# A change to a kernel

A Trainium2 kernel in raw Bass. Each change is traced through the code before it is run; then its result is given, and at the end why.

## The inputs

From the reference program:

~~~python
D_MODEL = 2048
BATCH = 1
SEQ = 512
DEPTH = 2
DEC_BATCH = 1
DEC_SEQ = 32
PAST_LEN = 256
CHUNK = 64
QBLOCK = 128
HEAD_DIM = 128
GROUP_W = D_MODEL // 4
H_FOX = GROUP_W // HEAD_DIM
H_BAND = GROUP_W // HEAD_DIM
H_SWA_Q = GROUP_W // HEAD_DIM
H_SWA_KV = H_SWA_Q // 2
H_MEM = 4
MEM_HD = GROUP_W // H_MEM
N_MEM = 256
BAND_PREV = 8
BAND_CTX = BAND_PREV * CHUNK
SWA_WINDOW = 128
SWA_PREV = SWA_WINDOW // CHUNK
REL_CLIP = 128
ROPE_THETA = 10000.0
LN_EPS = 1e-5
FORGET_BIAS_INIT = 3.0
NEG_INF = -1e30
ALPHA = (2 * DEPTH) ** 0.25
BETA = (8 * DEPTH) ** -0.25
FOX_W = H_FOX * HEAD_DIM
BAND_W = H_BAND * HEAD_DIM
SWA_Q_W = H_SWA_Q * HEAD_DIM
SWA_KV_W = H_SWA_KV * HEAD_DIM
MEM_W = H_MEM * MEM_HD
IN_SIZES = (FOX_W, FOX_W, FOX_W, H_FOX, BAND_W, BAND_W, BAND_W, SWA_Q_W, SWA_KV_W, SWA_KV_W, MEM_W, D_MODEL)
IN_TOTAL = sum(IN_SIZES)
kernel_name = 'hybrid_streaming_encoder_step'
~~~

The reference program's inputs, by name, type and shape:

~~~text
x_prompt: float32 [1, 512, 2048]
x_sample: float32 [1, 32, 2048]
cache_fox_k: float32 [2, 1, 256, 4, 128]
cache_fox_v: float32 [2, 1, 256, 4, 128]
cache_fox_logf: float32 [2, 1, 256, 4]
cache_band_k: float32 [2, 1, 256, 4, 128]
cache_band_v: float32 [2, 1, 256, 4, 128]
cache_swa_k: float32 [2, 1, 128, 2, 128]
cache_swa_v: float32 [2, 1, 128, 2, 128]
cache_mem_k: float32 [2, 1, 256, 4, 128]
cache_mem_v: float32 [2, 1, 256, 4, 128]
mem_prompt: float32 [1, 256, 2048]
ln_in_g: float32 [2048]
ln_in_b: float32 [2048]
w_in: float32 [2, 2048, 6660]
b_f: float32 [2, 4]
rel_bias: float32 [2, 4, 257]
sinks: float32 [2, 4]
w_mem_kv: float32 [2, 2048, 1024]
w_out: float32 [2, 2048, 2048]
ln_g: float32 [2, 2048]
ln_b: float32 [2, 2048]
~~~

## The kernel

This version passes the check below. Parts that the changes do not touch are left out, as marked.

~~~python
from contextlib import ExitStack
from itertools import count
import concourse.bass as bass
from concourse import mybir
ALU = mybir.AluOpType
ACT = mybir.ActivationFunctionType
F32 = mybir.dt.float32
F32R = mybir.dt.float32r
AX_X = mybir.AxisListType.X
P = 128
DM = 2048
KC = DM // P
SEQ, DEC, PAST = 512, 32, 256
TOK = SEQ + DEC
HALF = TOK // 2
DEPTH = 2
NMEM = 256
HD = 128
GH = 4
HEADS = 4 * GH
ALPHA = (2 * DEPTH) ** 0.25
EPS = 1e-5
SCALE = HD ** -0.5
NEG = -1e30
RELW = SEQ + P
TILES = [(i * P, P) for i in range(SEQ // P)] + [(SEQ, DEC)]
NT = len(TILES)
# ... lines 28 to 44 left out
        self.at = [sum(w + 1 for w in self.width[:i]) for i in range(NT)]
        self.order = [i for _, _, i in place]
CAUSAL = [list(range(i + 1)) for i in range(4)]
FOX = Group(CAUSAL, 2, DEC, [(1, 0, 2), (1, 384, 0), (2, 0, 1), (0, 0, 3), (3, 0, 4)])
BAND = Group(CAUSAL, 2, DEC, [(1, 0, 2), (1, 384, 0), (2, 0, 1), (0, 0, 3), (3, 0, 4)])
SWA = Group([[0], [0, 1], [1, 2], [2, 3]], 1, DEC, [(0, 0, 1), (0, 256, 2), (1, 0, 3), (1, 256, 0), (2, 0, 4)], sink=True)
# ... lines 51 to 63 stand in the diff
def own(eng, *values):
    out = []
    for v in values:
        if isinstance(v, int):
            out.append(v)
            continue
        reg = eng.alloc_register(f"held{next(REGISTER_NUMBER)}")
        eng.reg_mov(reg, v)
        out.append(eng.snap(reg, min_val=0, max_val=v.max_val))
    return out
# ... lines 74 to 79 stand in the diff
    def start(self, base):
        self.base, self.k = own(self.eng, base)[0], 0
    def step(self, ins):
        ins.then_inc(self.sem, 1)
        self.k += 1
    def wait(self):
        self.eng.wait_ge(self.sem, self.base + self.k)
    def link(self, ins):
        self.step(ins)
        self.wait()
def encoder_step(nc, wt, wff, bff, x_t, mem_t, fox_k, fox_v, fox_logf, band_k, band_v, swa_k, swa_v, mem_k, mem_v,
                 rel_pad, sinks, ln_gt, ln_bt, ident_d, causal_d, swa_mask_d, cos_d, sin_d,
                 y_o, fk_o, fv_o, fl_o, bk_o, bv_o, sk_o, sv_o, mk_o, mv_o):
    with ExitStack() as ctx:
        top = [nc.sbuf_base]
        top[0] += -top[0] % 64
        def sb_at(name, shape, off, dt=F32):
            return nc.alloc_sbuf_tensor_at(name, shape, dt, offset=off)
        def sb(name, shape, dt=F32):
            size = 4
            for s in shape[1:]:
                size *= s
            off = top[0]
            top[0] += size + -size % 64
            return sb_at(name, shape, off, dt)
        def sem(name):
            return ctx.enter_context(nc.semaphore(name))
# ... lines 107 to 118 stand in the diff
        MTH = sb("MTH", [P, KC, NMEM], F32R)
        MTR = sb_at("MTR", [P, KC, NMEM], top[0])
        MTL = sb("MTL", [P, KC, NMEM], F32R)
        arena_end, top[0] = top[0], arena
        KT = sb("KT", [P, TOK])
        QT = sb("QT", [P, TOK])
        VT = sb("VT", [P, TOK])
        ES = sb("ES", [P, TOK])
        GA = sb("GA", [P, TOK])
        V = sb("V", [P, NT, HD])
        S = sb("S", [P, SW])
        PT = sb("PT", [P, PTW])
        KTC = sb("KTC", [P, PAST])
        VC = sb("VC", [P, 2, HD])
# ... lines 133 to 135 left out
        top[0] = arena_end
# ... lines 137 to 139 left out
        ident = sb("ident", [P, P])
        causal = sb("causal", [P, P])
        swam = sb("swam", [P, 2 * P])
        cos = sb("cos", [P, TOK])
        sin = sb("sin", [P, TOK])
        snk = sb("snk", [P, DEPTH * GH])
        gT = sb("gT", [P, (DEPTH + 1) * KC])
        bT = sb("bT", [P, (DEPTH + 1) * KC])
        bF = sb("bF", [GH, DEPTH])
        WFR = sb("WFR", [P, DEPTH * KC, GH])
        WFF = sb("WFF", [P, KC, 2 * GH], F32R)
        CL = sb("CL", [GH, DEPTH * PAST])
        nmx = sb("nmx", [P, 8])
# ... lines 153 to 158 stand in the diff
                                    SPL[:, 4, PAST:2 * PAST])
        SUM1, SUM2, SHIFT, SQ = LNB[:, 0, :], LNB[:, 1, :], LNB[:, 2, :], [LNB[:, 3, :], LNB[:, 4, :]]
# ... lines 161 to 173 stand in the diff
        ld_vc = sem("ld_vc")
        ld_km = sem("ld_km")
        ld_vm = sem("ld_vm")
# ... lines 177 to 182 left out
        o_x = sem("o_x")
        o_fl = sem("o_fl")
        o_rows = sem("o_rows")
        o_y = sem("o_y")
        hi = sem("hi")
# ... lines 188 to 193 stand in the diff
        sh = sem("sh")
        zero = sem("zero")
        cen = sem("cen")
        sqr = sem("sqr")
        sm1 = sem("sm1")
        sm2 = sem("sm2")
        st = sem("st")
        m2 = sem("m2")
# ... lines 202 to 205 left out
        n2 = sem("n2")
        nx = sem("nx")
        to = sem("to")
        tf = sem("tf")
        xh = sem("xh")
        xl = sem("xl")
        ffh = sem("ffh")
        ffl = sem("ffl")
# ... lines 214 to 227 left out
        ve = sem("ve")
# ... lines 229 to 241 left out
        c_dl = sem("c_dl")
        c_df = sem("c_df")
        c_da = sem("c_da")
        c_db = sem("c_db")
        c_dc = sem("c_dc")
# ... lines 247 to 261 stand in the diff
            held, = own(eng, count)
            eng.wait_ge(s_one, 1)
            eng.wait_ge(sem, held)
# ... lines 265 to 284 stand in the diff
            sp.dma_start(WFR[:, :, :], wff).then_inc(s_const, 16)
            sp.dma_start(CL[:, :], fox_logf).then_inc(s_const, 16)
            def load_weights(first, last, tile, row):
                with sp.Fori(first, last) as m:
                    nc.cur_bb.disable_value_cache()
                    for s in range(2):
                        sp.wait_ge(lo, m * 2 + (tile + s - 1))
                        sp.dma_start(WR[:, s, :, :], wt[m * 2 + (row + s)]).then_inc(raw[s], 16)
# ... lines 293 to 296 left out
            sp.wait_ge(o_x, 16 * NG * (2 * DEPTH + 1))
        @block.tensor
        def _(pe):
            def gemm_half(n, s, hf, free):
# ... lines 301 to 303 left out
                for k in range(KC):
                    for i, (w, x) in enumerate(((WH, XH), (WL, XH), (WH, XL))):
                        mm = pe.matmul(GB[:, 2 * s + hf, 0:HALF], w[:, s, k, :],
                                       x[:, k, hf * HALF:(hf + 1) * HALF],
                                       start=(k == 0 and i == 0), stop=(k == KC - 1 and i == 2))
                if hf == 1:
                    mm.then_inc(zd, 1)
                return mm
            def out_tile(n, s, hf, free, split=None, middle=None):
                pe.wait_ge(lo, n + 1)
                pe.wait_ge(zf[s], free)
                for k in range(KC):
# ... lines 316 to 319 left out
                    for i, (w, x) in enumerate(((WH, XH), (WL, XH), (WH, XL))):
                        mm = pe.matmul(GB[:, 2 * s + hf, 0:HALF], w[:, s, k, :], x[:, k, half(hf)],
                                       start=(k == 0 and i == 0), stop=(k == KC - 1 and i == 2))
                mm.then_inc(zd, 1)
            def gemm(n, m, j, hf=None):
                for h in (range(2) if hf is None else [hf]):
                    mm = gemm_half(n + j, j % 2, h, m + j // 2)
                return mm
            def scores(g, u, fl=None):
                if g is FOX:
                    pe.wait_ge(flr, fl)
                for j, (b, col, i) in enumerate(g.place):
                    t0, r = TILES[i]
# ... lines 333 to 371 left out
            def mix(g, u, kl, vu=None, dm=None):
# ... lines 373 to 389 left out
                if g.own:
                    mm = pe.matmul(AB[:, 2, 0:DEC], V[0:DEC, 4, :], PT[0:DEC, 10 * P + 2 * DEC:10 * P + 3 * DEC],
# ... lines 392 to 407 left out
            def pair(n, m, u, kl, vu, dm, last):
# ... lines 409 to 443 left out
                mm = gemm(n, m, 9, 0)
                if last:
                    mm.then_inc(zh, 1)
                gemm(n, m, 9, 1)
            def mean_of_first(cols, banks):
                for b, c in zip(banks, cols):
# ... lines 450 to 490 stand in the diff
                        pe.wait_ge(tf, l * GH + max(f, 1))
                        pe.wait_ge(zf[i % 2], l * (LT // 2) + i // 2 + 2)
                        if f == 0:
                            pe.wait_ge(s_const, 16 * N_CONST)
                        for c in range(2):
                            mm = pe.transpose(GB[:, 1 + 2 * (f % 2), P * c:P * (c + 1)],
                                              MT[:, i % 2, P * c:P * (c + 1)], ident[:, :])
                        mm.then_inc(to, 1)
# ... lines 499 to 509 left out
                for h in range(2):
# ... lines 511 to 513 left out
                    def first_mean():
                        pe.wait_ge(zf[0], m + 1)
                        mean_of_first([half(h)], [h])
# ... lines 517 to 524 left out
        def _(act):
            chain = Chain(act, c_al)
            def w_hi(n, s, m):
                act.wait_ge(raw[s], 16 * m)
                act.copy(WH[:, s, :, :], WR[:, s, :, :]).then_inc(hi, 1)
# ... lines 530 to 533 left out
            def exps(g, u, kl=None):
                for j, i in enumerate(g.order):
# ... lines 536 to 538 left out
                    act.activation(s, s, ACT.Exp, bias=nmx[0:r, i:i + 1],
                                   accum_out=esum[0:r, i:i + 1]).then_inc(ex, 1)
            def take_v(vu):
                act.wait_ge(vt, vu + 1)
                act.copy(V[:, 0:4, :], AB[:, 3, :].rearrange("p (b d) -> p b d", b=4)).then_inc(ve, 1)
            def take_o(u, c):
                act.wait_ge(pv, 2 * u + 3)
                act.copy(OY[:, c, 0:SEQ], AB[:, 3, :]).then_inc(oe, 1)
# ... lines 547 to 583 left out
            def pair(n, m, u, vu, kl, dm, j, l):
# ... lines 585 to 597 left out
                act.mul(split2(QH), z2(0), SCALE).then_inc(qh, 1)
# ... lines 599 to 603 left out
                act.mul(split2(QH), z2(1), SCALE).then_inc(qh, 1)
# ... lines 605 to 632 left out
            def mem_load():
                for p in range(NQ):
                    cs = slice(p * KC // NQ, (p + 1) * KC // NQ)
                    act.dma_start(MTR[:, cs, :], mem_t[:, cs, :]).then_inc(ld_mem[p], 16)
            def mem_hi(r):
                for p in range(NQ):
                    cs = slice(p * KC // NQ, (p + 1) * KC // NQ)
                    act.wait_ge(ld_mem[p], 16 * (r + 1))
# ... lines 641 to 667 stand in the diff
                    act.wait_ge(nx, rnd * KC + c + 1)
                if split:
                    act.copy(XH[:, c, cols], OY[:, c, cols]).then_inc(xh, 1)
                if c % GC == GC - 1:
                    cs = slice(g * GC, (g + 1) * GC)
                    act.dma_start(y_o[cs, :, cols].rearrange("c p t -> p c t"), OY[:, cs, cols]).then_inc(o_x, 16)
            def mem_done(l, j):
# ... lines 675 to 682 left out
                        act.wait_ge(to, l * GH + j - 2 - GH + 1)
                act.copy(MT[:, s, :], GB[:, 2 * s, 0:NMEM]).then_inc(zf[s], 1)
# ... lines 685 to 715 stand in the diff
                    with act.Fori(0, GH) as h:
                        nc.cur_bb.disable_value_cache()
                        head(g, h * HEAD_TILES + (l * LT + first), h * 2 + (l * (LT // 2) + first // 2 + 1),
                             h + (l * HEADS + GH * gi), h + (l * V_UNITS + GH * gi), h + (l * K_LOADS + GH * gi),
                             h + GH * gi, l + 1 if g is FOX else None)
                for j in range(PAIRS):
                    pair(l * LT + C0 + j * PAIR_TILES, l * (LT // 2) + C0 // 2 + j * (PAIR_TILES // 2) + 1,
                         l * HEADS + 2 * GH + j * 4, l * V_UNITS + 2 * GH + j, l * K_LOADS + 2 * GH + j * 3,
                         l * GH + 2 * j, j, l)
# ... lines 725 to 731 stand in the diff
                        tile_done(n + c - c % 2, m + c // 2, c % 2, ahead=r < DEPTH or h == 0 or c < KC - 2)
                        if c == 0:
                            take_shift(rnd, [h], half(h))
# ... lines 735 to 759 left out
        def _(dve):
            chain = Chain(dve, c_dl)
            def w_lo(n, s):
                dve.wait_ge(hi, n + 1)
                dve.tensor_tensor(WL[:, s, :, :], WR[:, s, :, :], WH[:, s, :, :].bitcast(F32),
                                  ALU.subtract).then_inc(lo, 1)
            def soft_in(g, u, l=None, j=None, k=0):
# ... lines 767 to 770 left out
                for b, col, i in g.place:
                    t0, r = TILES[i]
                    w, at = g.width[i], g.at[i]
                    dve.wait_ge(sc[b], (l * 2 * GH + (GH if g is BAND else 0) + j if b == 3 else u) + 1)
                    src, dst = AB[0:r, b, col:col + w], S[0:r, at:at + w]
                    def add(c0, c1, bias, ):
# ... lines 777 to 940 left out
            def mem_lo(r):
                for p in range(NQ):
                    cs = slice(p * KC // NQ, (p + 1) * KC // NQ)
                    dve.wait_ge(m_hi, NQ * r + p + 1)
                    dve.tensor_tensor(MTL[:, cs, :], MTR[:, cs, :], MTH[:, cs, :].bitcast(F32), ALU.subtract) \
                        .then_inc(m_lo, 1)
            def centre(c, cols):
                dve.tensor_tensor(OY[:, c, cols], OY[:, c, cols], SHIFT[:, cols], ALU.subtract).then_inc(cen, 1)
            def add_up(rnd, c, cols):
                dve.wait_ge(cen, c + (rnd * KC + 1))
                dve.wait_ge(sm1, c + (rnd * KC + 1))
                dve.tensor_tensor(SUM1[:, cols], SUM1[:, cols], OY[:, c, cols], ALU.add).then_inc(sm1, 1)
            def add_squares(rnd, c, s, cols):
                dve.wait_ge(sqr, c + (rnd * KC + 1))
# ... lines 955 to 967 stand in the diff
                chain.link(dve.scalar_tensor_tensor(SCR[:, cols], RSTD[:, cols], -0.5, VE[:, cols], ALU.mult, ALU.mult))
                chain.link(dve.tensor_tensor(SCR[:, cols], SCR[:, cols], RSTD[:, cols], ALU.mult))
                chain.link(dve.scalar_tensor_tensor(RSTD[:, cols], SCR[:, cols], 1.5, RSTD[:, cols], ALU.add, ALU.mult))
                dve.scalar_tensor_tensor(nmr, mean, -1.0, inv, ALU.mult, ALU.mult).then_inc(bs, 1)
            def across(row, cols):
# ... lines 973 to 993 stand in the diff
                dve.sem_inc(released, count)
            dve.memset(one[:, :], 1.0)
# ... lines 996 to 1033 stand in the diff
                        take_turned(l, i - GH)
                chain = chains["ff"]
                dve.wait_ge(ffd, l + 1)
                bf = bF[:, l:l + 1]
                chain.link(dve.tensor_scalar(split2(LF), AB[0:GH, 0:2, 0:HALF], bf, None, ALU.add))
                dve.scalar_tensor_tensor(T1, LF, -1.0, LF, ALU.mult, ALU.max).then_inc(ffa, 1)
                dve.wait_ge(ffe, l + 1)
                dve.scalar_tensor_tensor(LF, LF, 0.0, T1, ALU.min, ALU.subtract).then_inc(flr, 1)
# ... lines 1042 to 1047 left out
                dve.tensor_tensor_scan(NR[:, SEQ + PAST:], unit.broadcast_to([GH, DEC]), LF[:, SEQ:TOK],
                                       NR[:, SEQ + PAST - 1:SEQ + PAST], ALU.mult, ALU.subtract).then_inc(ncr, 1)
                chain = heads_chain
                for gi, (g, first, key, csem) in enumerate(((FOX, A0, "fox", c_da), (BAND, B0, "band", c_db))):
                    with dve.Fori(0, GH) as h:
                        nc.cur_bb.disable_value_cache()
                        chain.sem = csem
# ... lines 1055 to 1059 left out
                chain = chains["pair"]
                for j in range(PAIRS):
                    pair(l * LT + C0 + j * PAIR_TILES, l * (LT // 2) + C0 // 2 + j * (PAIR_TILES // 2) + 1,
                         l * HEADS + 2 * GH + j * 4, l * V_UNITS + 2 * GH + j, l * K_LOADS + 2 * GH + j * 3, l, j)
                chain = chains["ln"]
                r = l + 1
                dve.wait_ge(gd, HEADS * (l + 1) + 1)
# ... lines 1067 to 1073 stand in the diff
                        dve.scalar_tensor_tensor(OY[:, c, cols], XR[:, s, cols], ALPHA, GB[:, 2 * s + h, 0:HALF],
                                                 ALU.mult, ALU.add).then_inc(zf[s], 1)
# ... lines 1076 to 1082 stand in the diff
                        add_up(rnd, c, cols)
                    if h == 1:
                        rstd(r, 0)
# ... lines 1086 to 1102 left out
                    elif r < DEPTH:
                        x_lo(r, 0, NG - 1)
            rstd(DEPTH, 1)
            for g in range(NG):
# ... lines 1107 to 1133 stand in the diff
                pool.dma_start(nc_rows, NR).then_inc(o_rows, 16)
                pool.wait_ge(o_rows, 16 * (l + 1))
# ... lines 1136 to 1138 left out
                pool.wait_ge(o_x, 16 * NG * (2 * l + 1))
                for s in range(2):
                    pool.dma_start(XR[:, s, 0:HALF], y_o[s, :, 0:HALF]).then_inc(ld_xr[s], 16)
                for gi, (g, first) in enumerate(((FOX, A0), (BAND, B0))):
                    with pool.Fori(0, GH) as h:
# ... lines 1144 to 1150 left out
                        if g is BAND:
                            pool.wait_ge(s_toep, 16 * DEPTH)
                        if g is FOX:
                            pool.dma_start(BI[:, :], nc_rows[h].partition_broadcast(P)).then_inc(ld_bias, 16)
                        else:
                            pool.dma_start(BI[:, 0:SEQ], toep[h + l * GH]).then_inc(ld_bias, 16)
                        pool.dma_start(VC[:, :, :], vc[l, h]).then_inc(ld_vc, 16)
                        wait_apart(pool, ld_bias, h * 16 + 16 * (l * 2 * GH + GH * gi + 1))
                        if g is FOX:
# ... lines 1160 to 1163 left out
                            pool.tensor_tensor(BD[0:DEC, SEQ:TOK], BI[0:DEC, SEQ + PAST:], causal[0:DEC, 0:DEC],
                                               ALU.add).then_inc(bdr, 1)
                        else:
                            pool.memset(BI[0:P // 2, SEQ - P // 2:SEQ], NEG).then_inc(bmr, 1)
# ... lines 1168 to 1171 left out
                with pool.Fori(0, PAIRS) as j:
# ... lines 1173 to 1179 left out
                    pool.dma_start(sk_o[l, j], KT[:, TOK - P - DEC:TOK]).then_inc(o_k, 16)
                    wait_apart(pool, zf[0], m + 2)
                    pool.dma_start(sv_o[l, j], VT[:, TOK - P - DEC:TOK]).then_inc(o_v, 16)
# ... lines 1183 to 1190 left out
                for h in range(2):
                    def load_residual(c, s):
                        pool.wait_ge(zf[s], l * (LT // 2) + (O0 + h * KC) // 2 + c // 2 + 1)
                        pool.dma_start(XR[:, s, half(h)], y_o[c, :, half(h)]).then_inc(ld_xr[s], 16)
# ... lines 1195 to 1201 left out
def kernel(**inputs):
# ... lines 1203 to 1207 left out
    def cols(w, c, n=P):
        return w[:, c:c + n].reshape(KC, P, n).transpose(1, 0, 2)
    fq, fk, fv, ff = 0, 512, 1024, 1536
# ... lines 1211 to 1235 left out
    x_all = np.concatenate([a["x_prompt"][0], a["x_sample"][0]], 0)
# ... lines 1237 to 1239 left out
    half = HD // 2
    inv = (10000.0 ** (-np.arange(half) / half)).astype(f32)
    ang = inv[:, None] * pos[None, :]
    cos = np.concatenate([np.cos(ang), np.cos(ang)], 0)
    sin = np.concatenate([-np.sin(ang), np.sin(ang)], 0)
    r = np.arange(P)
    causal = np.where(r[None, :] <= r[:, None], 0.0, NEG)
    ahead = np.arange(2 * P)[None, :] // 64 - r[:, None] // 64
    swa = np.where((ahead >= 0) & (ahead <= 2), 0.0, NEG)
    arrays = {
# ... lines 1250 to 1256 stand in the diff
        "band_k": keys(a["cache_band_k"]), "band_v": values(a["cache_band_v"]),
        "swa_k": keys(a["cache_swa_k"]), "swa_v": values(a["cache_swa_v"]).reshape(DEPTH, PAIRS, P, HD),
        "mem_k": keys(a["cache_mem_k"]), "mem_v": values(a["cache_mem_v"]),
        "rel_pad": np.pad(a["rel_bias"], ((0, 0), (0, 0), (SEQ + P - 257, 0)), mode="edge"),
        "sinks": a["sinks"].reshape(1, -1)[0],
# ... lines 1262 to 1290 left out
~~~

## The check

Each version is built for the chip and then run in the instruction-level simulator with its race detector on. The run must end, and the outputs must be finite and agree with the reference within bounds. A version can fail by a data race, a semaphore race, a deadlock, NaN or inf, wrong values, a read of memory that it has not written, or a refusal by the build. The simulator fills memory that was never written with NaN and refuses most reads of bytes that still belong to an earlier tile. The race detector takes semaphore waits and drains, with what follows from them, as order. Queue order serves between TensorE's matmuls and transposes, except in the row-tile case below; on another engine it does not order a compute instruction's write after an earlier compute instruction's read, whatever the distance. It also counts as data races, when nothing orders them, two engines on one PSUM bank and 32-partition quadrant, reads included; two matmuls from different row tiles of one tiling mode into one bank and quadrant; and two Pool instructions in which different Q7 cores both read or both write the same 16 partitions, the cores being counted from each operand's start partition. A wait on an engine's compute instruction covers its earlier compute instructions. Most reads of SBUF or PSUM bytes last written under another tensor's name are refused, padding included.

## Change 1, to the kernel above

~~~diff
--- before.py
+++ after.py
@@ -51,13 +51,26 @@
 MEM = Group([[0, 1]] * 4, 2, 0, [(0, 0, 0), (0, 256, 1), (1, 0, 2), (1, 256, 3), (2, 0, 4)])
 SW = sum(w + 1 for w in FOX.width)
 PTW = 10 * P + 3 * DEC
-PE_PLAN = [("mem", 0), ("stat", 0), ("mem", 1), ("mem", 2), ("mem", 3), ("mem", 4), ("mem", 5), ("mv", 4),
-           ("mem", 6), ("mv", 5), ("mem", 7), ("mv", 6), ("forget", 0), ("mv", 7)]
-ACT_PLAN = [("mem", 0), ("seed", 0), ("mem", 1), ("x", 0), ("mem", 2), ("x", 1), ("mem", 3), ("x", 2), ("mem", 4),
-            ("x", 3), ("mem", 5), ("mem", 6), ("mem", 7)]
-DVE_PLAN = [("w", 0), ("rstd", 0), ("norm", 0), ("w", 1), ("norm", 1), ("low", 0), ("w", 2), ("norm", 2), ("low", 1),
-            ("w", 3), ("norm", 3), ("low", 2), ("low", 3), ("w", 4), ("w", 5), ("mv", 4), ("w", 6), ("mv", 5),
-            ("mv", 6), ("mv", 7)]
+PE_PLAN = [
+    [("mem", 0), ("mem", 1), ("mem", 2), ("mem", 3), ("mem", 4), ("mem", 5), ("mv", 4), ("mem", 6), ("mv", 5),
+     ("mem", 7), ("mv", 6), ("forget", 0), ("mv", 7)],
+    [("mem", 0), ("stat", 0), ("mem", 1), ("mem", 2), ("mem", 3), ("mem", 4), ("mem", 5), ("mv", 4), ("mem", 6),
+     ("mv", 5), ("mem", 7), ("mv", 6), ("forget", 0), ("mv", 7)]]
+TURNED = {5: {2: 0, 5: 1, 8: 2, 11: 3, 14: 4}, 6: {2: 5, 5: 6, 8: 7, 11: 8, 14: 9},
+          7: {0: 10, 3: 11, 6: 12, 9: 13, 12: 14, 15: 15}}
+ACT_PLAN = [
+    [("sum", 0), ("square", 0), ("w1", 0), ("sum", 1), ("square", 1), ("mem", 0), ("sum", 2), ("square", 2),
+     ("mem", 1), ("square", 3), ("square", 4), ("seed", 0), ("mem", 2), ("mem", 3), ("mem", 4), ("sample", 0), ("x", 0),
+     ("mem", 5), ("x", 1), ("mem", 6), ("x", 2), ("x", 3), ("mem", 7)],
+    [("mem", 0), ("seed", 0), ("mem", 1), ("x", 0), ("mem", 2), ("x", 1), ("mem", 3), ("x", 2), ("mem", 4),
+     ("x", 3), ("mem", 5), ("mem", 6), ("mem", 7)]]
+DVE_PLAN = [
+    [("w1", 0), ("w", 0), ("sum", 3), ("sum", 4), ("w", 1), ("rstd", 0), ("norm", 0), ("norm", 1), ("w", 2),
+     ("norm", 2), ("norm", 3), ("norm", 4), ("w", 3), ("sample", 0), ("x", 0), ("w", 4), ("x", 1), ("mv", 4), ("w", 5),
+     ("x", 2), ("mv", 5), ("w", 6), ("x", 3), ("low", 0), ("low", 1), ("low", 2), ("low", 3), ("mv", 6), ("mv", 7)],
+    [("w", 0), ("rstd", 0), ("norm", 0), ("w", 1), ("norm", 1), ("low", 0), ("w", 2), ("norm", 2), ("low", 1),
+     ("w", 3), ("norm", 3), ("low", 2), ("low", 3), ("w", 4), ("w", 5), ("mv", 4), ("w", 6), ("mv", 5),
+     ("mv", 6), ("mv", 7)]]
 NG = 4
 GC = KC // NG
 NQ = 4
@@ -74,6 +87,8 @@
 REGISTER_NUMBER = count()
 def rounds(r, h):
     return 2 * r - 1 + h if r else 0
+def sums(r, h):
+    return 2 * (r - 1) + h
 class Chain:
     def __init__(self, eng, sem):
         self.eng, self.sem, self.base, self.k = eng, sem, 0, 0
@@ -107,12 +122,14 @@
         GB = ctx.enter_context(nc.psum_tensor("GB", [P, 4, 512], F32))
         AB = ctx.enter_context(nc.psum_tensor("AB", [P, 4, 512], F32))
         XH = sb("XH", [P, KC, TOK], F32R)
+        XT = sb_at("XT", [P, NT - 1, DM], top[0])
         XL = sb("XL", [P, KC, TOK], F32R)
         OY = sb("OY", [P, KC, TOK])
         WR = sb("WR", [P, 2, KC, P])
         WH = sb("WH", [P, 2, KC, P], F32R)
         WL = sb("WL", [P, 2, KC, P], F32R)
         lnb_at = top[0]
+        XTS = sb_at("XTS", [P, DM], top[0])
         LNB = sb("LNB", [P, 5, TOK])
         ones = sb("ones", [P, P])
         arena = top[0]
@@ -153,6 +170,7 @@
         esum = sb("esum", [P, 8])
         rsum = sb("rsum", [P, 8])
         one = sb("one", [P, 1])
+        XST = sb("XST", [P, 6, NT])
         assert top[0] <= nc.sbuf_usable_end, (top[0], nc.sbuf_usable_end)
         SPL = sb_at("SPL", [P, 5, TOK], lnb_at, F32R)
         KH, KL, QH, QL, KCH, KCL = (SPL[:, 0, :], SPL[:, 1, :], SPL[:, 2, :], SPL[:, 3, :], SPL[:, 4, 0:PAST],
@@ -161,13 +179,14 @@
         RSTD, NMR, VE, SCR = LNB[:, 0, :], LNB[:, 1, :], LNB[:, 3, :], LNB[:, 4, :]
         NR = LNB[0:GH, 0:2, :].rearrange("p s c -> p (s c)")[:, 0:SEQ + PAST + DEC]
         LF, T1 = LNB[0:GH, 3, :], LNB[0:GH, 4, :]
+        JUNK = OY[:, :, :].rearrange("p c t -> p (c t)")[:, 0:DM]
         nc_rows = nc.dram_tensor("nc_rows", (GH, SEQ + PAST + DEC), F32, kind="Internal").ap()
         rel_rows = nc.dram_tensor("rel_rows", (DEPTH * GH, P, RELW), F32, kind="Internal").ap()
         toep = bass.AP(rel_rows.tensor, P - 1, [[P * RELW, DEPTH * GH], [RELW - 1, P], [1, SEQ]])
         s_const = sem("s_const")
         s_toep = sem("s_toep")
-        s_x0 = sem("s_x0")
-        s_x = [sem(f"s_x{p + 1}") for p in range(NQ)]
+        s_turn = sem("s_turn")
+        s_x = [sem(f"s_x{i}") for i in range(NT)]
         raw = [sem("raw0"), sem("raw1")]
         ld_mem = [sem(f"ld_mem{p}") for p in range(NQ)]
         ld_kc = sem("ld_kc")
@@ -188,6 +207,17 @@
         lo = sem("lo")
         zd = sem("zd")
         zf = [sem("zf0"), sem("zf1")]
+        x_sum = sem("x_sum")
+        x_mean = sem("x_mean")
+        x_sq = sem("x_sq")
+        x_ve = sem("x_ve")
+        x_sd = sem("x_sd")
+        x_norm = sem("x_norm")
+        x_turn = sem("x_turn")
+        x_smp = sem("x_smp")
+        x_smph = sem("x_smph")
+        c_dx = sem("c_dx")
+        c_ax = sem("c_ax")
         m_hi = sem("m_hi")
         m_lo = sem("m_lo")
         mu0 = sem("mu0")
@@ -247,15 +277,17 @@
         c_al = sem("c_al")
         s_one = sem("s_one")
         block = ctx.enter_context(nc.Block())
-        N_CONST = 11
+        N_CONST = 8
+        N_TURN = 3
         def z2(slot):
             return GB[:, 2 * slot:2 * slot + 2, 0:HALF]
         def split2(t):
             return t.rearrange("p (h c) -> p h c", h=2)
         def half(h):
             return slice(h * HALF, (h + 1) * HALF)
-        def every(r, h):
-            return slice(0, TOK) if r == 0 else half(h)
+        def token_rows(i):
+            r = TILES[i][1]
+            return XT[0:r, i, :] if i < NT - 1 else XTS[0:r, :]
         def pt_col(j):
             return PT[:, P * j:P * (j + 1)]
         def wait_apart(eng, sem, count):
@@ -265,20 +297,16 @@
         @block.sync
         def _(sp):
             sp.dma_start(WR[:, 0, :, :], wt[0]).then_inc(raw[0], 16)
-            sp.dma_start(OY[:, 0, :], x_t[:, 0, :]).then_inc(s_x0, 16)
-            def load_x(p):
-                cs = slice(max(p * KC // NQ, 1), (p + 1) * KC // NQ)
-                sp.dma_start(OY[:, cs, :], x_t[:, cs, :]).then_inc(s_x[p], 16)
-            load_x(0)
-            load_x(1)
             for p in range(NQ):
                 cs = slice(p * KC // NQ, (p + 1) * KC // NQ)
                 sp.dma_start(MTR[:, cs, :], mem_t[:, cs, :]).then_inc(ld_mem[p], 16)
-            sp.dma_start(WR[:, 1, :, :], wt[1]).then_inc(raw[1], 16)
-            load_x(2)
-            load_x(3)
-            for dst, src in ((ident, ident_d), (causal, causal_d), (swam, swa_mask_d), (cos, cos_d), (sin, sin_d),
-                             (gT, ln_gt), (bT, ln_bt)):
+            for i, (t0, r) in enumerate(TILES):
+                if i == 1:
+                    sp.dma_start(WR[:, 1, :, :], wt[1]).then_inc(raw[1], 16)
+                sp.dma_start(token_rows(i), x_t[t0:t0 + r, :]).then_inc(s_x[i], 16)
+            for dst, src in ((ident, ident_d), (gT, ln_gt), (bT, ln_bt)):
+                sp.dma_start(dst[:, :], src).then_inc(s_turn, 16)
+            for dst, src in ((causal, causal_d), (swam, swa_mask_d), (cos, cos_d), (sin, sin_d)):
                 sp.dma_start(dst[:, :], src).then_inc(s_const, 16)
             sp.dma_start(snk[:, :], sinks.partition_broadcast(P)).then_inc(s_const, 16)
             sp.dma_start(bF[:, :], bff).then_inc(s_const, 16)
@@ -450,41 +478,62 @@
                     mm = pe.matmul(AB[:, b, 0:HALF], ones[:, :], OY[:, 0, c], start=True, stop=True)
                 mm.then_inc(mu0, 1)
             def statistics(r, hs):
-                rnd = rounds(r, hs[-1]) if r else 0
+                rnd = sums(r, hs[-1])
                 pe.wait_ge(sm1, KC * (rnd + 1) + 1)
                 pe.wait_ge(sm2, KC * (rnd + 1) + 2)
                 for i, total in enumerate((SUM1, SUM2)):
                     for h in hs:
                         mm = pe.matmul(AB[:, 2 * i + h, 0:HALF], ones[:, :], total[:, half(h)], start=True, stop=True)
                 mm.then_inc(st, 1)
-            def mem_tile(l, j):
+            def turn_x(c):
+                if c == 0:
+                    pe.wait_ge(s_turn, 16 * N_TURN)
+                    pe.wait_ge(x_norm, NT)
+                    for k in range(KC):
+                        mm = pe.transpose(AB[:, 3, DEC * k:DEC * (k + 1)], XTS[0:DEC, P * k:P * (k + 1)],
+                                          ident[0:DEC, 0:DEC])
+                    mm.then_inc(x_turn, 1)
+                if c >= 3:
+                    pe.wait_ge(nx, c - 2)
+                for i in range(NT - 1):
+                    mm = pe.transpose(AB[:, c % 3, P * i:P * (i + 1)], XT[:, i, P * c:P * (c + 1)], ident[:, :])
+                mm.then_inc(x_turn, 1)
+            def mem_tile(l, j, turned):
                 s, n = j % 2, l * LT + j
                 pe.wait_ge(lo, n + 1)
                 pe.wait_ge(zf[s], l * (LT // 2) + j // 2 + 1)
                 for k in range(KC):
                     if j == 0 and k % (KC // NQ) == 0:
                         pe.wait_ge(m_lo, NQ * l + k // (KC // NQ) + 1)
+                    if k in turned:
+                        turn_x(turned[k])
                     for i, (w, x) in enumerate(((WH, MTH), (WL, MTH), (WH, MTL))):
                         mm = pe.matmul(GB[:, 2 * s, 0:NMEM], w[:, s, k, :], x[:, k, :],
                                        start=(k == 0 and i == 0), stop=(k == KC - 1 and i == 2))
                 mm.then_inc(zd, 1)
             pe.wait_ge(s_one, 1)
-            pe.wait_ge(s_x0, 16)
-            mean_of_first([half(0), half(1)], [0, 1])
             for l in range(DEPTH):
-                for kind, i in PE_PLAN:
+                for kind, i in PE_PLAN[l]:
                     if kind == "mem":
-                        mem_tile(l, i)
+                        mem_tile(l, i, TURNED.get(i, {}) if l == 0 else {})
                     elif kind == "stat":
-                        statistics(l, [0, 1] if l == 0 else [1])
+                        statistics(l, [1])
                     elif kind == "forget":
                         pe.wait_ge(ffl, l + 1)
+                        pe.wait_ge(xh, KC * (rounds(l, 1 if l else 0) + 1))
+                        if l == 0:
+                            pe.wait_ge(nx, KC)
+                            pe.wait_ge(x_smph, 1)
+                        for h in range(2):
+                            for k in range(KC):
+                                for i, w in enumerate((0, GH)):
+                                    mm = pe.matmul(AB[0:GH, h, 0:HALF], WFF[:, k, w:w + GH], XH[:, k, half(h)],
+                                                   start=(k == 0 and i == 0), stop=False)
                         for k in range(KC):
                             pe.wait_ge(xl, NG * rounds(l, 1 if l else 0) + k // GC + 1)
                             for h in range(2):
-                                for i, (w, x) in enumerate(((0, XH), (GH, XH), (0, XL))):
-                                    mm = pe.matmul(AB[0:GH, h, 0:HALF], WFF[:, k, w:w + GH], x[:, k, half(h)],
-                                                   start=(k == 0 and i == 0), stop=(k == KC - 1 and i == 2))
+                                mm = pe.matmul(AB[0:GH, h, 0:HALF], WFF[:, k, 0:GH], XL[:, k, half(h)],
+                                               start=False, stop=(k == KC - 1))
                         mm.then_inc(ffd, 1)
                     else:
                         f = i - GH
@@ -641,27 +690,21 @@
                     act.copy(MTH[:, cs, :], MTR[:, cs, :]).then_inc(m_hi, 1)
             def take_shift(rnd, banks, cols):
                 act.wait_ge(mu0, rnd + 1)
-                if len(banks) == 2:
-                    act.mul(split2(SHIFT), AB[:, 0:2, 0:HALF], KC).then_inc(sh, 1)
-                else:
-                    act.mul(SHIFT[:, cols], AB[:, banks[0], 0:HALF], KC).then_inc(sh, 1)
+                act.mul(SHIFT[:, cols], AB[:, banks[0], 0:HALF], KC).then_inc(sh, 1)
             def square(rnd, c, s, cols):
                 act.wait_ge(cen, c + (rnd * KC + 1))
                 act.wait_ge(sm2, c + (rnd * KC + 1))
                 act.activation(SQ[s][:, cols], OY[:, c, cols], ACT.Square).then_inc(sqr, 1)
             def seed(r, h):
-                rnd, cols = rounds(r, h), every(r, h)
+                rnd, cols = sums(r, h), half(h)
                 act.wait_ge(st, rnd + 1)
-                if r == 0:
-                    act.activation(split2(SCR), AB[:, 0:2, 0:HALF], ACT.Square).then_inc(m2, 1)
-                else:
-                    act.activation(SCR[:, cols], AB[:, h, 0:HALF], ACT.Square).then_inc(m2, 1)
+                act.activation(SCR[:, cols], AB[:, h, 0:HALF], ACT.Square).then_inc(m2, 1)
                 act.wait_ge(vr, rnd + 1)
                 chain.link(act.activation(SCR[:, cols], VE[:, cols], ACT.Ln))
                 act.activation(RSTD[:, cols], SCR[:, cols], ACT.Exp, scale=-0.5).then_inc(sd, 1)
             def x_chunk(r, h, c, split=True):
-                rnd, cols, at, g = rounds(r, h), every(r, h), r * KC + c, c // GC
-                act.wait_ge(n2, NG * rnd + g + 1)
+                rnd, cols, at, g = rounds(r, h), half(h), r * KC + c, c // GC
+                act.wait_ge(n2, NG * sums(r, h) + g + 1)
                 act.activation(OY[:, c, cols], OY[:, c, cols], ACT.Identity, bias=bT[:, at:at + 1],
                                scale=gT[:, at:at + 1]).then_inc(nx, 1)
                 if split or c % GC == GC - 1:
@@ -685,31 +728,61 @@
                 if j < GH:
                     act.wait_ge(zf[s], l * (LT // 2) + j // 2 + 2)
                     act.dma_start(mk_o[l, j], MT[:, s, :]).then_inc(o_mk[s], 16)
+            def first_sum(i):
+                r = TILES[i][1]
+                act.wait_ge(s_x[i], 16)
+                act.activation(JUNK[0:r, :], token_rows(i), ACT.Identity,
+                               accum_out=XST[0:r, 0, i:i + 1]).then_inc(x_sum, 1)
+            def first_square(i):
+                r = TILES[i][1]
+                act.wait_ge(x_mean, i + 1)
+                act.activation(JUNK[0:r, :], token_rows(i), ACT.Square, bias=XST[0:r, 1, i:i + 1],
+                               accum_out=XST[0:r, 2, i:i + 1]).then_inc(x_sq, 1)
+            def first_seed():
+                act.wait_ge(x_ve, 1)
+                act.activation(XST[:, 4, :], XST[:, 3, :], ACT.Ln).then_inc(c_ax, 1)
+                act.wait_ge(c_ax, 1)
+                act.activation(XST[:, 4, :], XST[:, 4, :], ACT.Exp, scale=-0.5).then_inc(x_sd, 1)
+            def first_sample():
+                act.wait_ge(x_smp, 1)
+                act.copy(XH[:, :, SEQ:TOK], OY[:, :, SEQ:TOK]).then_inc(x_smph, 1)
+            def first_hi(g):
+                for c in range(g * GC, (g + 1) * GC):
+                    act.wait_ge(nx, c + 1)
+                    act.copy(XH[:, c, 0:SEQ], OY[:, c, 0:SEQ]).then_inc(xh, 1)
+                cs = slice(g * GC, (g + 1) * GC)
+                act.dma_start(y_o[cs].rearrange("c p t -> p c t"), OY[:, cs, :]).then_inc(o_x, 16)
             w_hi(0, 0, 1)
-            take_shift(0, [0, 1], None)
-            for p in range(NQ):
-                if p == 1:
-                    mem_hi(0)
-                if p == 2:
-                    w_hi(1, 1, 1)
-                with act.Fori(p * KC // NQ // 2, (p + 1) * KC // NQ // 2) as q:
-                    nc.cur_bb.disable_value_cache()
-                    for s in range(2):
-                        square(0, q * 2 + s, s, slice(0, TOK))
-            act.wait_ge(s_const, 16 * N_CONST)
+            mem_hi(0)
+            act.preload_act_table_set("natural_log_exp_and_others")
             for l in range(DEPTH):
-                act.copy(WFF[:, :, 0:GH], WFR[:, l * KC:(l + 1) * KC, :]).then_inc(ffh, 1)
-                hl = 1 if l else 0
-                for kind, i in ACT_PLAN:
-                    if kind == "seed":
-                        seed(l, hl)
+                if l:
+                    act.copy(WFF[:, :, 0:GH], WFR[:, l * KC:(l + 1) * KC, :]).then_inc(ffh, 1)
+                for kind, i in ACT_PLAN[l]:
+                    if kind == "w1":
+                        w_hi(1, 1, 1)
+                    elif kind == "sum":
+                        first_sum(i)
+                    elif kind == "square":
+                        first_square(i)
+                    elif kind == "sample":
+                        act.wait_ge(s_const, 16 * N_CONST)
+                        act.copy(WFF[:, :, 0:GH], WFR[:, 0:KC, :]).then_inc(ffh, 1)
+                        first_sample()
+                    elif kind == "seed" and l == 0:
+                        first_seed()
+                    elif kind == "seed":
+                        seed(l, 1)
+                    elif kind == "x" and l == 0:
+                        first_hi(i)
                     elif kind == "x":
                         for c in range(i * GC, (i + 1) * GC):
-                            x_chunk(l, hl, c)
+                            x_chunk(l, 1, c)
                     else:
                         mem_done(l, i)
                 act.wait_ge(ffa, l + 1)
                 chain.link(act.activation(T1, T1, ACT.Exp, scale=-1.0))
+                act.preload_act_table_set("natural_log")
                 act.activation(T1, T1, ACT.Ln, bias=1.0).then_inc(ffe, 1)
                 act.wait_ge(o_x, 16 * NG * (2 * l + 1))
                 for gi, (g, first) in enumerate(((FOX, A0), (BAND, B0))):
@@ -725,7 +798,7 @@
                 r = l + 1
                 for h in range(2):
                     n, m = l * LT + O0 + h * KC, l * (LT // 2) + (O0 + h * KC) // 2 + 1
-                    rnd = rounds(r, h)
+                    rnd = sums(r, h)
                     if h == 1:
                         seed(r, 0)
                     for c in range(KC):
@@ -955,13 +1028,9 @@
                 dve.wait_ge(sm2, c + (rnd * KC + 2))
                 dve.tensor_tensor(SUM2[:, cols], SUM2[:, cols], SQ[s][:, cols], ALU.add).then_inc(sm2, 1)
             def rstd(r, h):
-                rnd, cols = rounds(r, h), every(r, h)
-                if r == 0:
-                    mean, mean_sq = AB[:, 0:2, 0:HALF], AB[:, 2:4, 0:HALF]
-                    ve, scr, nmr, inv = split2(VE), split2(SCR), split2(NMR), split2(RSTD)
-                else:
-                    mean, mean_sq = AB[:, h, 0:HALF], AB[:, 2 + h, 0:HALF]
-                    ve, scr, nmr, inv = VE[:, cols], SCR[:, cols], NMR[:, cols], RSTD[:, cols]
+                rnd, cols = sums(r, h), half(h)
+                mean, mean_sq = AB[:, h, 0:HALF], AB[:, 2 + h, 0:HALF]
+                ve, scr, nmr, inv = VE[:, cols], SCR[:, cols], NMR[:, cols], RSTD[:, cols]
                 dve.wait_ge(m2, rnd + 1)
                 dve.scalar_tensor_tensor(ve, mean_sq, EPS, scr, ALU.add, ALU.subtract).then_inc(vr, 1)
                 dve.wait_ge(sd, rnd + 1)
@@ -973,21 +1042,63 @@
                 t = row[:, cols]
                 return t.unsqueeze(1).broadcast_to([P, GC, cols.stop - cols.start])
             def normalise(r, h, g):
-                rnd, cols, cs = rounds(r, h), every(r, h), slice(g * GC, (g + 1) * GC)
+                rnd, cols, cs = sums(r, h), half(h), slice(g * GC, (g + 1) * GC)
                 dve.tensor_tensor(OY[:, cs, cols], OY[:, cs, cols], across(RSTD, cols), ALU.mult).then_inc(n1, 1)
                 dve.wait_ge(n1, NG * rnd + g + 1)
                 if g == 0:
                     dve.wait_ge(bs, rnd + 1)
                 dve.tensor_tensor(OY[:, cs, cols], OY[:, cs, cols], across(NMR, cols), ALU.add).then_inc(n2, 1)
             def x_lo(r, h, g):
-                rnd, cols, cs = rounds(r, h), every(r, h), slice(g * GC, (g + 1) * GC)
+                rnd, cols, cs = rounds(r, h), half(h) if r else slice(0, SEQ), slice(g * GC, (g + 1) * GC)
                 dve.wait_ge(xh, rnd * KC + (g + 1) * GC)
                 dve.tensor_tensor(XL[:, cs, cols], OY[:, cs, cols], XH[:, cs, cols].bitcast(F32), ALU.subtract) \
                     .then_inc(xl, 1)
+            def gate_weights_low(l):
+                dve.wait_ge(ffh, l + 1)
+                dve.tensor_tensor(WFF[:, :, GH:2 * GH], WFR[:, l * KC:(l + 1) * KC, :], WFF[:, :, 0:GH].bitcast(F32),
+                                  ALU.subtract).then_inc(ffl, 1)
             def take_turned(l, f):
                 dve.wait_ge(to, l * GH + f + 1)
                 dve.wait_ge(o_mv[f % 2], 16 * (l * (GH // 2) + f // 2 + 1))
                 dve.tensor_copy(MVN[:, f % 2, :], GB[:, 1 + 2 * (f % 2), 0:NMEM]).then_inc(tf, 1)
+            def first_sum(i):
+                r = TILES[i][1]
+                dve.wait_ge(s_x[i], 16)
+                dve.tensor_reduce(XST[0:r, 0, i:i + 1], token_rows(i), AX_X, ALU.add).then_inc(x_sum, 1)
+            def first_mean(i):
+                r = TILES[i][1]
+                dve.wait_ge(x_sum, i + 1)
+                dve.tensor_scalar(XST[0:r, 1, i:i + 1], XST[0:r, 0, i:i + 1], -1.0 / DM, None, ALU.mult) \
+                    .then_inc(x_mean, 1)
+            def first_rstd():
+                ve, inv, t = XST[:, 3, :], XST[:, 4, :], XST[:, 5, :]
+                dve.wait_ge(x_sq, NT)
+                dve.tensor_scalar(ve, XST[:, 2, :], 1.0 / DM, EPS, ALU.mult, ALU.add).then_inc(x_ve, 1)
+                dve.wait_ge(x_sd, 1)
+                chain.link(dve.scalar_tensor_tensor(t, inv, -0.5, ve, ALU.mult, ALU.mult))
+                chain.link(dve.tensor_tensor(t, t, inv, ALU.mult))
+                chain.link(dve.scalar_tensor_tensor(inv, t, 1.5, inv, ALU.add, ALU.mult))
+            def first_norm(i):
+                r, x = TILES[i][1], token_rows(i)
+                dve.tensor_scalar(x, x, XST[0:r, 1, i:i + 1], XST[0:r, 4, i:i + 1], ALU.add, ALU.mult) \
+                    .then_inc(x_norm, 1)
+            def first_sample():
+                def every_token(t):
+                    return t[:, 0:KC].unsqueeze(2).broadcast_to([P, KC, DEC])
+                dve.wait_ge(x_turn, 1)
+                x = OY[:, :, SEQ:TOK]
+                chain.link(dve.tensor_tensor(x, AB[:, 3, :].rearrange("p (c t) -> p c t", c=KC), every_token(gT),
+                                             ALU.mult))
+                dve.tensor_tensor(x, x, every_token(bT), ALU.add).then_inc(x_smp, 1)
+            def first_affine(g):
+                for c in range(g * GC, (g + 1) * GC):
+                    dve.wait_ge(x_turn, c + 2)
+                    dve.tensor_scalar(OY[:, c, 0:SEQ], AB[:, c % 3, :], gT[:, c:c + 1], bT[:, c:c + 1], ALU.mult,
+                                      ALU.add).then_inc(nx, 1)
+            def first_sample_low():
+                dve.wait_ge(x_smph, 1)
+                dve.tensor_tensor(XL[:, :, SEQ:TOK], OY[:, :, SEQ:TOK], XH[:, :, SEQ:TOK].bitcast(F32), ALU.subtract)
+            dve.memset(XST[:, :, :], 1.0)
             dve.memset(esum[:, :], 1.0)
             for released, count in ((zd, 1), (zf[0], 1), (zf[1], 1), (tf, 1), (gd, 1), (oe, 2), (pv, 2), (sm1, 1),
                                     (sm2, 2)):
@@ -996,38 +1107,40 @@
             dve.memset(ones[:, :], 1.0 / DM).then_inc(s_one, 1)
             dve.wait_ge(s_one, 1)
             w_lo(0, 0)
-            dve.wait_ge(zero, 1)
-            dve.wait_ge(sh, 1)
-            for step, p in (("centre", 0), ("centre", 1), ("mem", 0), ("weights", 1), ("centre", 2), ("centre", 3)):
-                if step == "mem":
-                    mem_lo(0)
-                    continue
-                if step == "weights":
-                    w_lo(1, 1)
-                    continue
-                dve.wait_ge(s_x[p], 16)
-                with dve.Fori(p * KC // NQ // 2, (p + 1) * KC // NQ // 2) as q:
-                    nc.cur_bb.disable_value_cache()
-                    for s in range(2):
-                        centre(q * 2 + s, slice(0, TOK))
-            dve.wait_ge(cen, KC)
-            dve.tensor_reduce(SUM1, OY[:, :, :].rearrange("p c t -> p t c"), AX_X, ALU.add).then_inc(sm1, KC)
-            dve.wait_ge(s_const, 16 * N_CONST)
-            chains = {"ln": Chain(dve, c_dl), "ff": Chain(dve, c_df), "pair": Chain(dve, c_dc)}
+            mem_lo(0)
+            chains = {"first": Chain(dve, c_dx), "ln": Chain(dve, c_dl), "ff": Chain(dve, c_df), "pair": Chain(dve, c_dc)}
             heads_chain = chain
             for l in range(DEPTH):
-                chain = chains["ln"]
-                dve.wait_ge(ffh, l + 1)
-                dve.tensor_tensor(WFF[:, :, GH:2 * GH], WFR[:, l * KC:(l + 1) * KC, :], WFF[:, :, 0:GH].bitcast(F32),
-                                  ALU.subtract).then_inc(ffl, 1)
-                hl = 1 if l else 0
-                for kind, i in DVE_PLAN:
-                    if kind == "rstd":
-                        rstd(l, hl)
+                chain = chains["ln" if l else "first"]
+                if l:
+                    gate_weights_low(l)
+                for kind, i in DVE_PLAN[l]:
+                    if kind == "w1":
+                        first_mean(0)
+                        w_lo(1, 1)
+                        first_mean(1)
+                    elif kind == "sum":
+                        if i == 3:
+                            first_mean(2)
+                        first_sum(i)
+                        first_mean(i)
+                    elif kind == "sample":
+                        first_sample()
+                    elif kind == "x":
+                        first_affine(i)
+                    elif kind == "rstd" and l == 0:
+                        first_rstd()
+                    elif kind == "rstd":
+                        rstd(l, 1)
+                    elif kind == "norm" and l == 0:
+                        first_norm(i)
                     elif kind == "norm":
-                        normalise(l, hl, i)
+                        normalise(l, 1, i)
                     elif kind == "low":
-                        x_lo(l, hl, i)
+                        if l == 0 and i == 0:
+                            gate_weights_low(0)
+                            first_sample_low()
+                        x_lo(l, 1 if l else 0, i)
                     elif kind == "w":
                         w_lo(l * LT + i + 2, i % 2)
                     else:
@@ -1067,7 +1180,7 @@
                 dve.memset(LNB[:, 0:2, :], 0.0).then_inc(zero, 1)
                 for h in range(2):
                     n, m = l * LT + O0 + h * KC, l * (LT // 2) + (O0 + h * KC) // 2 + 1
-                    rnd, cols = rounds(r, h), half(h)
+                    rnd, cols = sums(r, h), half(h)
                     def residual(c, s):
                         dve.wait_ge(zd, n + c + 2)
                         dve.wait_ge(ld_xr[s], 16 * (l * KC + h * (KC // 2) + c // 2 + 1))
@@ -1076,7 +1189,7 @@
                     def summed(c, s):
                         residual(c, s)
                         if c == 0:
-                            dve.wait_ge(zero, l + 2)
+                            dve.wait_ge(zero, l + 1)
                             dve.wait_ge(sh, rnd + 1)
                         dve.wait_ge(zf[s], m + c // 2 + 1)
                         centre(c, cols)
@@ -1107,27 +1220,16 @@
                 normalise(DEPTH, 1, g)
         @block.gpsimd
         def _(pool):
-            def sum_up(r, c, s):
-                pool.wait_ge(sqr, r * KC + c + 1)
-                pool.wait_ge(sm2, r * KC + c + 2)
-                pool.tensor_tensor(SUM2, SUM2, SQ[s], ALU.add).then_inc(sm2, 1)
-            pool.memset(LNB[:, 0:2, :], 0.0).then_inc(zero, 1)
-            pool.wait_ge(zero, 1)
-            for p in range(NQ):
-                with pool.Fori(p * KC // NQ // 2, (p + 1) * KC // NQ // 2) as q:
-                    nc.cur_bb.disable_value_cache()
-                    for s in range(2):
-                        sum_up(0, q * 2 + s, s)
             for i, done in enumerate((o_k, o_v, o_mv[0], o_mv[1])):
                 pool.dma_start(rsum[i:i + 1, NT:NT + 1], ident_d[0:1, 0:1]).then_inc(done, 16)
-            for i in range(DEPTH):
-                src = bass.AP(rel_pad.tensor, i * GH * RELW, [[RELW, GH], [0, P], [1, RELW]])
-                pool.dma_start(rel_rows[i * GH:(i + 1) * GH], src).then_inc(s_toep, 16)
             for l in range(DEPTH):
                 for i in range(GH, 2 * GH):
                     pool.wait_ge(tf, l * GH + i - GH + 2)
                     pool.dma_start(mv_o[l, i - GH], MVN[:, i % 2, :].rearrange("p (b d) -> p b d", b=2)) \
                         .then_inc(o_mv[i % 2], 16)
+                for i in range(DEPTH if l == 0 else 0):
+                    src = bass.AP(rel_pad.tensor, i * GH * RELW, [[RELW, GH], [0, P], [1, RELW]])
+                    pool.dma_start(rel_rows[i * GH:(i + 1) * GH], src).then_inc(s_toep, 16)
                 pool.wait_ge(flr, l + 1)
                 pool.dma_start(fl_o[l], LF).then_inc(o_fl, 16)
                 pool.wait_ge(ncr, l + 1)
@@ -1250,7 +1352,7 @@
         "wt": np.stack(layers).reshape(DEPTH * WT, P, KC, P),
         "wff": np.concatenate([cols(a["w_in"][l], ff, GH) for l in range(DEPTH)], 1),
         "bff": a["b_f"].T,
-        "x_t": x_all.T.reshape(KC, P, TOK).transpose(1, 0, 2),
+        "x_t": x_all,
         "mem_t": a["mem_prompt"][0].T.reshape(KC, P, NMEM).transpose(1, 0, 2),
         "fox_k": keys(a["cache_fox_k"]), "fox_v": values(a["cache_fox_v"]),
         "fox_logf": a["cache_fox_logf"][:, 0].transpose(2, 0, 1).reshape(GH, -1),
~~~

### Trace

1. The hunks, in order.
 - Plans become per layer, and `TURNED` places x transposes inside mem tiles 5 to 7.
 - `sums` numbers the LayerNorm statistics rounds; `rounds` stays for `xh`, `xl` and `nx`.
 - `XT` overlays `XL`, `XTS` overlays `LNB`, `XST` is new, and `JUNK` is a view of `OY`.
 - `s_turn` and the `x_*` semaphores, `c_dx` and `c_ax` are added, and `s_x0` and the old `s_x` become `s_x[0..4]`; `N_CONST` becomes 8 and `N_TURN` 3.
 - SP loads tokens by rows.
 - PE gains `turn_x` (AB banks 0 to 2 for the prompt, bank 3 for the sample), and `forget` is split into an XH pass and an XL pass.
 - ACT gains `first_sum`, `first_square`, `first_seed`, `first_sample` and `first_hi`.
 - DVE gains the matching helpers and `dve.memset(XST[:, :, :], 1.0)`; round 0 of the old statistics goes.
 - Pool loses `sum_up` and its `zero` memset, and the `rel_rows` DMAs move later.
 - The host passes `x_all` untransposed.

2. Overlays. `XT` takes 4·2048·4 = 32768 bytes inside the 16·544·4 = 34816 of `XL`. `XTS` takes 8192 of the 10880 bytes of `LNB`. Can `x_lo` write `XL` while PE still reads `XT`? DVE reaches `("low", 0)` after `first_affine(3)`, whose last wait is `x_turn >= 17`. That is one sample increment plus 16 chunks, so every transpose is done. ACT's reads of `XT` are covered by `dve.wait_ge(x_sq, NT)`.

3. Constants. Four small tables plus `snk`, `bF`, `WFR` and `CL` make 8, which matches `N_CONST`; `ident`, `gT` and `bT` make 3. DVE lost its `s_const` wait. `gate_weights_low` waits on `ffh`, which ACT raises after `act.wait_ge(s_const, 16 * N_CONST)`, so `bF`, `cos` and the rest are covered. DVE's read of `gT` follows `x_turn`, which PE raises after `s_turn`.

4. Deadlock, layer 0.
 - DVE `w1`: `first_mean(0)` needs `x_sum` 1 (ACT `sum` 0). `w_lo(1, 1)` needs `hi` 2; ACT's `w1` follows `square` 0, which needs `x_mean` 1, already given.
 - `x_sum` has two incrementing engines. DVE's `first_sum(3)` follows `first_mean(2)`, which waited for 3, so 4 and 5 can only be DVE's own.
 - `first_rstd` needs `x_sq` 5. ACT's squares 3 and 4 follow `mem` 1, which needs `lo` 2, already given.
 - PE mem 5 needs `lo` 6 from DVE `("w", 3)`, which stands before `sample`. `turn_x(0)` needs `x_norm` 5, also before it.
 - `turn_x(3)` needs `nx` 1 and `turn_x(4)` needs `nx` 2; DVE's `x` 0 supplies 4. Mem 6 needs `lo` 7 from `("w", 4)`, and c = 9 needs `nx` 7 out of `x` 1's 8. Mem 7 needs `lo` 8 from `("w", 5)`; c = 15 needs `nx` 13, which `x` 3's first chunk gives.
 - PE's `mv` 6 needs `tf` 2, given by DVE's `mv` 4.
 The hidden parts of `mem_done` are not printed; on the visible counts no cycle forms.

5. PSUM. Does `turn_x(c)` meet DVE on bank `c % 3`? `pe.wait_ge(nx, c - 2)` means chunk c−3 has been read. Bank 3 is filled once. `forget` writes banks 0 and 1 after `pe.wait_ge(nx, KC)`; in layer 1 the `xh >= 48` wait follows `n2`, hence the `rstd` reads. The open mem group lies in GB, so the transposes do not disturb its bits.

6. Counts. With `sums(1, 0) = 0`, `sm1` starts at 1 and `sm2` at 2, as `add_up` and `add_squares` expect. `zero` now rises once per layer, and `dve.wait_ge(zero, l + 1)` agrees. `rounds(1, 1) = 2` gives `xh` 48, the sum of 16 for round 0 and 32 for layer 1. These agree.

7. `XST`, a new buffer written by two engines. DVE executes `dve.memset(XST[:, :, :], 1.0)` at the start of its stream with no `then_inc` of its own. The increment of a later compute instruction, such as `s_one`, would cover it for whoever waits there. Does ACT wait on any DVE increment before it writes `XST`?
 ACT's stream is `w_hi(0, 0, 1)`, which waits `raw[0] >= 16`; `mem_hi(0)`, which waits `ld_mem[p] >= 16`; the table preload; then `("sum", 0)`. That does `act.wait_ge(s_x[0], 16)` and writes `accum_out=XST[0:r, 0, i:i + 1]`.

8. Could those waits carry a DVE order transitively? `raw[0]`, `ld_mem` and `s_x[0]` are all raised by SP DMAs: `WR[:, 0]`, the four `MTR` pieces and `token_rows(0)`. SP waits on nothing before issuing them. The old ACT prelude had `take_shift(0, ...)`, which waited on `mu0` and so on PE and `s_one`; that is removed. ACT's first wait on DVE is `act.wait_ge(x_mean, i + 1)` in `first_square(0)`, after the `first_sum(0)` write. In the other direction, DVE's memset waits on nothing.

9. So the memset of all 128 partitions of `XST` and the accumulator write of `XST[0:128, 0, 0]` are two writes to the same bytes by two engines that nothing orders. The Trainium skill's architecture page says engines run in parallel and synchronize only through semaphores. In practice the memset, 30 elements per partition, comes far ahead of a DMA arrival, so values would stay right; the detector judges by order, not by time. Lines 530–533 near `w_hi` are left out; the printed `w_hi` and `mem_hi` bodies show no DVE wait.

10. `JUNK`. ACT's `first_square(3)` and `first_square(4)` both write `JUNK` with no wait between them that covers the first. That is write after write on one queue; the check's text excludes queue order only for a write after a read, so this is left open. DVE's later write to `OY` in `first_sample` follows `x_sq` 5.

11. Sample path. `first_sample_low` has no increment, but the `xl` increment of the following `x_lo` on DVE covers it. `first_hi`'s DMA reads the sample columns of `OY` after ACT's `x_smp` wait. Pool's moved `rel_rows` DMAs still precede the `s_toep` wait.

12. Weighing. Overlays, counts, PSUM banks and the plan order close on printed lines. The unordered pair in step 9 is met on every schedule and at the first layer-0 ACT reduction, ahead of the open `JUNK` question. The forecast is a data race on `XST` between DVE's memset and ACT's `first_sum(0)`.

Verdict before the run: it fails with a data race (chance of passing: 14 in 100).

### Result

The version failed with a data race.

~~~text
RaceCondition: Single-core race (core 0)
WRITE(XST_93) without proper synchronization with prior op WRITE(XST_93) which is DVE instruction #1, but this WRITE is only synchronized with DVE instructions through #0.
Prior Instruction I-11180 : DVE Memset out=[dt.float32@XST_93_set:[[30, 128], [1, 30]]] mode=Const constant=1065353216 
Current Instruction I-9217 : ACT Activation wait:S[s_x0]>=16 out=[dt.float32@OY_52_set:[[8704, 128], [1, 2048]], dt.float32@XST_93_set:[[30, 128], [1, 1]]] in=[dt.float32@XT_50_set:[[8192, 128], [1, 2048]], 0, 1, 0] func=ActivationFunctionType.Identity  update:S[x_sum]++1
Prior Instruction Traceback:
  File 
~~~

## Trying a fix

Steps 7 to 9 found this fault: DVE Memset #1 (I-11180) and ACT's accumulator write (I-9217, `s_x0 >= 16`) meet in `XST_93`. ACT needs a wait on DVE; `s_one`, raised by DVE's later memset of `ones`, covers #1 without a new semaphore.

~~~diff
--- before.py
+++ after.py
@@ -756,4 +756,5 @@
             mem_hi(0)
             act.preload_act_table_set("natural_log_exp_and_others")
+            act.wait_ge(s_one, 1)
             for l in range(DEPTH):
                 if l:
~~~

`s_one` rises once, after the `XST` memset in DVE's stream, so every ACT access to `XST` follows it. DVE waits on nothing before that increment, hence no cycle, and no count changes. DVE's own `XST` writes already follow its `s_one` wait. The main risk is a hidden second fault: the unsynchronised ACT writes of `JUNK`, left open in step 10, or something in left-out lines. Chance of passing: 70 in 100.

The patched version failed with a data race.

~~~text
RaceCondition: Single-core race (core 0)
WRITE(OY_52) without proper synchronization with prior op WRITE(OY_52) which is Activation instruction #7, but this WRITE is only synchronized with Activation instructions through #6.
Prior Instruction I-9220 : ACT Activation wait:S[x_mean]>=1 out=[dt.float32@OY_52_set:[[8704, 128], [1, 2048]], dt.float32@XST_93_set+10:[[30, 128], [1, 1]]] in=[dt.float32@XT_50_set:[[8192, 128], [1, 2048]], dt.float32@XST_93_set+5:[[30, 128], [1, 1]], 1, 0] func=ActivationFunctionType.Square  update:S[x_sq]++1
Current Instruction I-9224 : ACT Activation wait:S[s_x1]>=16 out=[dt.float32@OY_52_set:[[8704, 128], [1, 2048]], dt.float32@XST_93_set+1:[[30, 128], [1, 1]]] in=[dt.float32@XT_50_set+2048:[[8192, 128], [1, 2048]], 0, 1, 0] func=ActivationFunctionType.Identity  update:S[x_sum]++1
~~~

### A second try, on top of the first

The first fault is gone; one that it hid now shows. Activation #7 (I-9220) is `first_square(0)`, waiting `x_mean >= 1`; I-9224 is `first_sum(1)`, waiting only `s_x1 >= 16`. Both write all 2048 `JUNK` columns of `OY_52`. ACT is synchronised through #6 only: nothing before `("sum", 1)` waits for that square's `x_sq`, so queue order did not serve, settling step 10. Change 1 set it off with one `JUNK` for ten reductions. Square 4 after square 3 shares the slip. Squares 0 to 2 are ordered after their sums through `x_mean`. Each `first_sum(i)` and `first_square(i)` on ACT follows exactly i squares, so one wait, `x_sq >= i`, in both helpers orders every pair without more memory.

~~~diff
--- before.py
+++ after.py
@@ -732,4 +732,5 @@
                 r = TILES[i][1]
                 act.wait_ge(s_x[i], 16)
+                act.wait_ge(x_sq, i)
                 act.activation(JUNK[0:r, :], token_rows(i), ACT.Identity,
                                accum_out=XST[0:r, 0, i:i + 1]).then_inc(x_sum, 1)
@@ -737,4 +738,5 @@
                 r = TILES[i][1]
                 act.wait_ge(x_mean, i + 1)
+                act.wait_ge(x_sq, i)
                 act.activation(JUNK[0:r, :], token_rows(i), ACT.Square, bias=XST[0:r, 1, i:i + 1],
                                accum_out=XST[0:r, 2, i:i + 1]).then_inc(x_sq, 1)
~~~

ACT alone raises `x_sq`, once per square, and each new wait asks only for squares already issued ahead of it: 0, 0, 1, 1, 2, 2, 3, 4 in plan order. No cycle can form, and DVE's `x_sq >= 5` is unchanged. DVE's later `OY` writes already follow that wait. In-place updates of `XST` and the sample columns are linked. A third hidden fault in the many new stages or left-out lines remains the main risk. Chance of passing: 69 in 100.

The patched version passed the check.

The pass confirms both waits together: `act.wait_ge(s_one, 1)` and the `x_sq` waits in the two helpers (not run on a chip). The patch cures both faults with real order and keeps the whole change. On squares 0 to 2 and `first_sum(0)` the `x_sq` wait adds no order. "Ten reductions" is wrong: eight on ACT write `JUNK`, since DVE's two sums do not.

## Why change 1 failed

The rule for `XST` comes from the check's race detector. The Trainium skill's architecture page agrees: unsynchronized access to one memory is a real hazard. A late memset would replace a sum by 1.0. Harm on a chip is likely rare, since the memset comes early and the activation waits for a DMA (not run).

The second run shows that the check asks for order within ACT as well: two writes of the same bytes on one engine other than TensorE need a semaphore wait or a drain that covers the first, even where nothing reads the bytes. Before the change, squares went to the two `SQ` buffers, and the `sm2` wait covered the earlier user of each.

The trace in hindsight. The forecast was right. Steps 7 to 9 decided it: the memset without an increment, ACT's waits on DMA loads alone, and the first DVE wait only at `x_mean`. Recounted: 6·5 = 30 elements per partition, `x_turn` 1 + 16 = 17, `xh` 16·3 = 48, constants 4 + 4 = 8.

The first run stopped at the first race, so it did not settle the `JUNK` doubt of step 10. The second run did: writes of `JUNK` on one queue do race, and they meet as early as `first_square(0)` and `first_sum(1)`, before the squares 3 and 4 that step 10 names.

Step 4 left part of `mem_done` open, and step 9 noted that lines 530–533 near `w_hi` are left out. The first message settles the latter: the ACT write was synchronized with DVE through #0 only. Step 9's remark that values would stay right is not run.

To carry over: when one engine memsets a buffer and another engine then reads or writes the same bytes, an accumulator output included, look for an order between the two, such as a wait, direct or through other engines, on the increment of that memset or of a later compute instruction of its engine; waits on DMA loads that do not themselves follow the memset give no such order. Check a shared throwaway output the same way: successive writes to the same bytes on one engine other than TensorE need a wait or a drain that covers the earlier one.
